# A change to a kernel

A Trainium2 kernel in raw Bass. Each change is traced through the code before it is run; then its result is given, and at the end why.

## The inputs

From the reference program:

~~~python
D_MODEL = 1024
BATCH = 1
SEQ = 512
DEPTH = 2
DA_HEADS = 4
DA_QK_DIM = 64
DA_V_DIM = 2 * DA_QK_DIM
DA_QK_WIDTH = DA_HEADS * 2 * DA_QK_DIM
DA_WIDTH = DA_HEADS * DA_V_DIM
ROPE_THETA = 500000.0
ROT_DIM = DA_QK_DIM // 4
Q_BLOCK = 128
HG_HEADS = 4
HG_K_DIM = 128
HG_V_DIM = 128
HG_K_WIDTH = HG_HEADS * HG_K_DIM
HG_V_WIDTH = HG_HEADS * HG_V_DIM
HG_CHUNK = 64
FFN_HIDDEN = -(-8 * D_MODEL // (3 * 256)) * 256
NORM_EPS = 1e-6
IN_SIZES = (DA_QK_WIDTH, DA_QK_WIDTH, DA_WIDTH,
            HG_K_WIDTH, HG_K_WIDTH, HG_K_WIDTH, HG_V_WIDTH, HG_V_WIDTH,
            D_MODEL, D_MODEL)
IN_WIDTH = sum(IN_SIZES)
D_MIX = D_MODEL
HEAD_DIM = 64
D_SC = D_MIX // 4
D_ATT = D_MIX // 2
D_CC = D_MIX // 4
N_Q_HEADS = D_ATT // HEAD_DIM
N_KV_HEADS = 2
GQA_GROUP = N_Q_HEADS // N_KV_HEADS
SC_WIDTH = 3
CC_WIDTH = 31
WINDOW = 128
BLOCK = 128
ROPE_THETA_2 = 10000.0
D_FF = 2816
LN_EPS = 1e-5
ALPHA = (2.0 * DEPTH) ** 0.25
BETA = (8.0 * DEPTH) ** -0.25
def setup_inputs(seed=0):
    out = dict(first_inputs(seed))
    for name, value in second_inputs(seed + 1).items():
        if name != "x":
            out[name + "_2"] = value
    return out
def setup_inputs(seed=0):
    import zlib
    import numpy as np
    out = dict(_drawn_inputs(seed))
    spreads = {}
    factors = {'da_norm': 4.342,
     'hg_norm': 6.102,
     'ffn_norm': 2.739,
     'attn_sink_2': 8.0,
     'cc_conv_b_2': 8.0,
     'cc_ln_g_2': 8.0,
     'cc_ln_b_2': 8.0}
    for name, (base, spread) in spreads.items():
        noise = np.random.default_rng([zlib.crc32(name.encode()), seed]).standard_normal(out[name].shape)
        drawn = base * np.exp(spread * noise) if base else spread * noise
        out[name] = __import__('jax').numpy.asarray(drawn.astype(out[name].dtype))
    for name, factor in factors.items():
        out[name] = (out[name] * factor).astype(out[name].dtype)
    return out
~~~

## The kernel

This version passes the check below. Parts that the changes do not touch are left out, as marked.

~~~python
import math
from contextlib import ExitStack
import numpy as np
import concourse.bass as bass
from concourse import mybir
FP = mybir.dt.float32
FR = mybir.dt.float32r
BF = mybir.dt.bfloat16
U8 = mybir.dt.uint8
I32 = mybir.dt.int32
ALU = mybir.AluOpType
ACT = mybir.ActivationFunctionType
AX = mybir.AxisListType
T = 512
# ... lines 15 to 20 stand in the diff
POOL_LO = (0, 1, 2, 3, 4)
POOL_MX = range(0, 16, 2)
EPS_RMS = 1e-6
EPS_LN = 1e-5
ALPHA = (2.0 * DEPTH) ** 0.25
BIG = 1e30
PCOL = {}
_n = 0
for _name, _k in (("attn_norm", 16), ("ffn_norm", 16), ("final_norm", 8), ("da_norm", 8), ("hg_norm", 8),
                  ("lb", 16), ("ln1", 32), ("ln2", 32), ("ln3", 32), ("sc_w", 12), ("cc_w", 124), ("cc_b", 4), ("cc_g", 4), ("cc_lb", 4),
# ... lines 31 to 54 left out
class Queue:
    def __init__(self, sem, lat=60.0):
        self.sem = sem
# ... lines 58 to 61 left out
    def do(self, fn, *after, sig=True, cost=70.0):
        waits = {}
        for s, v in flat(after):
            self.clock = max(self.clock, s.t[v])
            if self.seen.get(s, 0) < v:
                self.seen[s] = v
                waits[s] = v
        self.clock += cost
        self.ops.append((list(waits.items()), fn, self.sem if sig else None, 1))
        if sig:
            self.sem.n += 1
            self.sem.t[self.sem.n] = self.clock + self.lat
            return (self.sem, self.sem.n)
        return None
    def dma(self, out, in_, sem, *after):
        n = 1
        for d in out.shape:
            n *= d
        self.do(lambda e: e.dma_start(out, in_), *after, sig=False, cost=n * 4 / 350.0)
        w, fn, _, _ = self.ops[-1]
        self.ops[-1] = (w, fn, sem, 16)
        sem.n += 16
        sem.t[sem.n] = self.clock + 2000.0
        return (sem, sem.n)
    def last(self):
        return (self.sem, self.sem.n)
    def emit(self, e):
        for waits, fn, sem, inc in self.ops:
# ... lines 90 to 92 left out
            if sem is not None:
                ins.then_inc(sem.h, inc)
class Buf:
    def __init__(self, ap, free=None):
        self.ap = ap
        self.free = free if free is not None else []
class Ring:
    def __init__(self, bufs):
        self.all = list(bufs)
        self.q = list(bufs)
    def pop(self):
        b = min(self.q, key=lambda b: when(b.free))
        self.q.remove(b)
        return b
    def get(self):
        while not self.q:
            yield None
        return self.pop()
    def get2(self):
        while len(self.q) < 2:
            yield None
        return self.pop(), self.pop()
    def put(self, buf, *toks):
        buf.free = list(toks)
        self.q.append(buf)
    def renew(self, toks):
        assert len(self.q) == len(self.all), "a buffer is still out"
        for b in self.q:
            b.free = list(toks)
# ... lines 122 to 124 left out
        self.th = [None] * len(hi)
        self.tl = [None] * len(lo)
# ... lines 127 to 134 left out
def build_program(nc, a, stop=None):
    ctx = ExitStack()
    with ctx:
        P = Prog()
        nsem = [0]
        def sem():
            nsem[0] += 1
            return Sem(ctx.enter_context(nc.semaphore(f"s{nsem[0]}")))
        PE, AC, DV, PO = Queue(sem(), 200.0), Queue(sem()), Queue(sem()), Queue(sem())
        SP = Queue(sem())
        base = BASE
        names = [0]
        def at(off, cols, dt=FP, name=None):
            names[0] += 1
            t = nc.alloc_sbuf_tensor_at(f"{name or 'm'}_{names[0]}", [128, cols], dt, offset=base + off)
            return t
        KB = 1024
        off = [0]
        def take(nbytes):
            o = off[0]
            off[0] += (nbytes + 31) // 32 * 32
            assert off[0] <= LIMIT - base, (off[0], LIMIT - base)
            return o
        def here(cols, dt=FP, size=4, name=None):
            return at(take(cols * size), cols, dt, name)
# ... lines 160 to 166 stand in the diff
        nsink = here(16, name="nsink")
        M_off = take(8 * 1024)
        R = here(512, name="R")
        msk = here(7 * 128, U8, 1, name="msk")
        lbt = here(40, name="lbt")
# ... lines 172 to 182 stand in the diff
        wlo = [here(1024, FR, name="wlo") for _ in range(NR)]
        X_off = take(16 * KB)
        X = [at(X_off + 2 * KB * k, 512, name="X") for k in range(8)]
        Hh = [here(512, FR, name="Hh") for _ in range(8)]
        Hl = [here(512, FR, name="Hl") for _ in range(8)]
# ... lines 188 to 190 left out
        def big(kb, cols, dt=FP, size=4, name=None):
            o = int(kb * KB)
            assert o + cols * size <= BIGSZ, (name, kb, BIGSZ / KB)
            return at(B0 + o, cols, dt, name)
        ps = [ctx.enter_context(nc.psum_tensor(f"ps{i}", [128, 512], FP)) for i in range(8)]
        banks = Ring([Buf(ps[i]) for i in range(8)])
        def bank():
            while len(banks.q) < NS.reserve:
                yield None
            b = banks.pop()
            if when(b.free) > PE.clock:
                yield b.free
            return b
        def fence():
            return [PE.last(), AC.last(), DV.last(), PO.last()]
# ... lines 206 to 213 left out
        def act(out, in_, func, *after, bias=0.0, scale=1.0, accum=None):
            want = ACT_SET.get(func)
            n = cols_of(out)
            cost = 0.834 * n + (52 if in_psum(in_) else 93) + (93 if accum is not None else 0)
            if not isinstance(bias, float) or not isinstance(scale, float):
                cost += 93
            if want is not None and cur_set[0] != want:
                cur_set[0] = want
                AC.do(lambda e: e.preload_act_table_set(want), sig=False, cost=1283)
            if accum is None:
                return AC.do(lambda e: e.activation(out, in_, func, bias=bias, scale=scale), *after, cost=cost)
            return AC.do(lambda e: e.activation(out, in_, func, bias=bias, scale=scale, accum_out=accum), *after,
                         cost=cost)
        def tt(out, x, y, op, *after, q=None):
            n = cols_of(out)
            return (q or DV).do(lambda e: e.tensor_tensor(out, x, y, op), *after,
                                cost=68 + n * (2.26 if q is PO else 1.042))
        def ts(out, x, s1, s2, o1, o2, *after, q=None):
            n = cols_of(out)
            cost = 68 + n * (1.18 if q is PO else 1.042 if in_psum(x) else 0.521)
            if s2 is None:
                return (q or DV).do(lambda e: e.tensor_scalar(out, x, s1, None, o1), *after, cost=cost)
            return (q or DV).do(lambda e: e.tensor_scalar(out, x, s1, s2, o1, o2), *after, cost=cost)
        def stt(out, x, s, y, o1, o2, *after):
            n = cols_of(out)
            return DV.do(lambda e: e.scalar_tensor_tensor(out=out, in0=x, scalar=s, in1=y, op0=o1, op1=o2), *after,
                         cost=68 + 1.16 * n)
        def copy(out, x, *after):
            return DV.do(lambda e: e.tensor_copy(out, x), *after,
                         cost=68 + cols_of(out) * (1.042 if in_psum(x) else 0.521))
# ... lines 244 to 248 left out
        def mm(out, l, r, start, stop, *after, sig=False):
            n = cols_of(out)
            if l.dtype == FP:
                cost = max(4 * 0.4167 * n + 4, 213)
            elif l.dtype == FR:
                cost = 0.4167 * n + 3 if n >= 256 else 216
            else:
                cost = 0.4167 * n + 3
            return PE.do(lambda e: e.matmul(out, l, r, start=start, stop=stop), *after, sig=sig, cost=cost)
        def tr(out, x, *after, sig=False):
            return PE.do(lambda e: e.transpose(out, x, ident), *after, sig=sig, cost=110)
# ... lines 260 to 266 left out
        NS = State()
        NS.R_ready = False
        NS.ready = False
        NS.reserve = 3
        chunks = []
        s_raw = [sem() for _ in range(NR)]
# ... lines 273 to 294 left out
        first, side = [], []
# ... lines 296 to 312 left out
        def spawn(g, lst=None):
            lst = side if lst is None else lst
            lst.append([g, None])
            return lst[-1]
        def advance():
# ... lines 318 to 326 left out
            _, _, lst, ent = min(ents, key=lambda v: v[:2])
# ... lines 328 to 333 left out
        NS.stuck = 0
        NS.evacs = 0
        NS.evaced = 0
        jobs = []
        def job(chs, nb, evac, before=None):
# ... lines 339 to 351 left out
        def run_jobs():
            for ids, segs, nb, evac, before in jobs:
# ... lines 354 to 356 left out
                for c, sg in zip(ids, segs):
# ... lines 358 to 360 left out
                    for i, (k, A, kt, b, st, sp) in enumerate(sg):
# ... lines 362 to 374 left out
                        mm(out, wh, A.hi[kt], st, False, hi_tok[c], A.th[kt], free)
                        mm(out, wh, A.lo[kt], False, False, A.tl[kt])
                        done[c] = mm(out, wl, A.hi[kt], False, sp, lo_tok[c], sig=True)
                        A.rd[kt] = done[c]
                        A.nrd[kt] += 1
# ... lines 380 to 387 stand in the diff
        t_c = SP.dma(prm[:, :], a["prm"], s_c)
        t_c = SP.dma(cst[:, :], a["cst"], s_c)
        def early_loads():
            load(0)
            for k in range(8):
                SP.dma(X[k][:, :], a["xT"][:, 512 * k:512 * k + 512], s_x[k])
# ... lines 394 to 399 stand in the diff
            NS.t_q = SP.dma(wst[:, :], a["wmask"], s_p)
            NS.t_q = SP.dma(mst[:, :], a["msk"], s_p)
        def col(name, i, n=1):
            return prm[:, PCOL[name] + i:PCOL[name] + i + n]
# ... lines 404 to 410 stand in the diff
            t = tt(w0, lbraw[:, :, 0, :], lbraw[:, :, 1, :], ALU.max, t_c)
            t0 = tt(w1, lbraw[:, :, 0, :], w0, ALU.subtract, t)
            t1 = tt(w2, lbraw[:, :, 1, :], w0, ALU.subtract, t0)
# ... lines 414 to 446 left out
        def tables():
# ... lines 448 to 469 left out
            for rnd in range(2):
# ... lines 471 to 475 left out
                if rnd == 0:
                    t = stt(ang[:, :], n1[:, :], -d3, ang[:, :], ALU.mult, ALU.add, t)
            t = ts(ang[:, :], ang[:, :], 3.1415925, -3.1415925, ALU.min, ALU.max, t)
            t1 = act(S_t[:, :], ang[:, :], ACT.Sin, t, scale=col("rsgn", 0))
            t2 = act(m1[:, :], ang[:, :], ACT.Sin, t, scale=0.5)
            t2 = act(m1[:, :], m1[:, :], ACT.Square, t2)
            yield [t2]
# ... lines 483 to 503 stand in the diff
                t = mm(b.ap[:, j:j + 1], sq[:, 128 * j:128 * j + 128], ones[:, 0:1], True, True, t_sq, t_c,
                       b.free, sig=(j == 3))
            s = yield from st_ring.get()
            yield [t]
            t = ts(s.ap[:, 0:4], b.ap[:, 0:4], scale, eps, ALU.mult, ALU.add, t, s.free)
            banks.put(b, t)
            t = PO.do(lambda e: e.tensor_tensor(s.ap[:, 4:8], s.ap[:, 0:4], pm05[:, 0:4], ALU.pow), t, t_pm, cost=960)
# ... lines 511 to 517 stand in the diff
        pm05 = nlam[:, 4:8]
        t_pm = PO.do(lambda e: e.memset(pm05, -0.5))
        slot = []
        for s in range(2):
# ... lines 522 to 525 left out
            sl.q, sl.V, sl.bg = [big(20 * s + 14 + 2 * i, 512) for i in range(3)]
            slot.append(sl)
        AT_r = Ring([Buf(big(76, 2048)), Buf(at(M_off, 2048))])
# ... lines 529 to 535 stand in the diff
        gateR = [big(o, 512, FR) for o in g_off]
        oH = Acts([at(X_off + 2 * KB * h, 512, FR) for h in range(4)],
                  [at(X_off + 8 * KB + 2 * KB * h, 512, FR) for h in range(4)])
        oD = Acts([big(o, 512, FR) for o in (42, 20, 34, 36)], [big(76 + 2 * h, 512, FR) for h in range(4)])
        daQ = [big(2 * i, 512, FR) for i in range(2)]
        daK = [big(o, 512, FR) for o in (4, 6, 108)]
# ... lines 542 to 547 left out
        FT = Ring([Buf(big(o, 512)) for o in (88, 90, 98, 100, 102, 104, 106)])
        H = Acts([t[:, :] for t in Hh], [t[:, :] for t in Hl])
        HP = Acts(H.hi, H.lo)
# ... lines 551 to 556 left out
        def prep_x(k, gname, gi, tok, hfree, sfree):
            def g():
# ... lines 559 to 569 left out
                H.tl[k] = stt(H.lo[k], X[k][:, :], col(gname, gi), H.hi[k].bitcast(FP), ALU.mult, ALU.subtract,
                              th, hfree)
                H.th[k] = th
            H.th[k] = H.tl[k] = None
            if k == 7:
                NS.R_ready = False
# ... lines 576 to 582 stand in the diff
        class Head:
            pass
        def hg_gate(st, l, h, d, bk, tok):
# ... lines 586 to 634 left out
        def hg_main(st, l, h, prev):
# ... lines 636 to 694 left out
            tq = [tt(Q[:, 640 - 512 * d:1152 - 512 * d], q[:, :], E[:, 512 * d:512 * d + 512], ALU.mult, st.eg, st.q)
# ... lines 696 to 758 left out
            st.last_g = fence()
        def norm_out(b, t, gcol, extra, st, O, h, ofree):
            nb = yield from NB.get()
            yield [t]
            to = act(nb_o[:, :], b.ap[:, :], ACT.Copy, t, nb.free)
# ... lines 764 to 770 stand in the diff
                while st.bg is None:
                    yield None
                t = tt(nb_r[:, :], nb_r[:, :], extra[:, :], ALU.mult, t, st.bg)
            yield [t]
            th = act(O.hi[h], nb_r[:, :], ACT.Copy, t, ofree())
# ... lines 776 to 834 left out
        def da_block(st, l, qt):
            sm = yield from st_ring.get()
            mx, ng, su, r_ = (sm.ap[:, 2 * i:2 * i + 2] for i in range(4))
# ... lines 838 to 907 left out
        s_re = [sem() for _ in range(8)]
        s_sp = sem()
        scr = a["scr"]
        xtok = [(s_x[k], 16) for k in range(8)]
        def w1(name, l, n):
            return a[name][l, n]
        def in_job(l, n, evac, before=None):
            job([(a["win1"][l, n], 1024, [(k, H, k, 0, k == 0, k == 7) for k in range(8)])], 1, evac, before)
        def first_block(l):
# ... lines 917 to 1054 left out
            for n in range(8):
                def ev(b, t, n=n):
                    def g():
                        x_ = yield from TMP.get()
                        y_ = yield from TMP.get()
# ... lines 1060 to 1091 left out
        def up_job(w, j, fix, ev, bef=None):
            A = HP if fix and j < NFIX else H
            if fix and j in (POOL_MX if fix[0] == 'ln1' else POOL_LO):
                on_pool.add(len(chunks))
            job([(w, 1024, [(k, A, k, 0, k == 0, k == 7) for k in range(8)])], 1, ev, bef)
        def ffn(gu, dn, acc, useR, before=None, fix=None):
            for n in range(22):
                s_ = {}
# ... lines 1100 to 1107 stand in the diff
                        if useR:
                            t1 = tt(x_.ap[:, :], b[0].ap[:, :], R[:, :], ALU.mult, t, NS.tR, x_.free)
                            banks.put(b[0], t1)
                            yield [t1]
                            s["t"] = act(x_.ap[:, :], x_.ap[:, :], ACT.Silu, t1)
                        else:
                            s["t"] = act(x_.ap[:, :], b[0].ap[:, :], ACT.Silu, t, x_.free)
                            banks.put(b[0], s["t"])
                        s["g"] = x_
                    spawn(g())
                def ev_U(b, t, s=s_, n=n):
# ... lines 1119 to 1132 stand in the diff
                            t1 = tt(y_.ap[:, :], y_.ap[:, :], x_.ap[:, :], ALU.mult, t1, s["t"])
                        else:
                            t1 = tt(y_.ap[:, :], b[0].ap[:, :], x_.ap[:, :], ALU.mult, t, s["t"], y_.free)
                            banks.put(b[0], t1)
                        FT.put(x_, t1)
# ... lines 1138 to 1165 left out
        def ffn_a(l):
            def acc(n, b, t):
                xtok[n] = tt(X[n][:, :], X[n][:, :], b.ap[:, :], ALU.add, t, xtok[n])
                banks.put(b, xtok[n])
                if l == 0:
                    prep_x(n, "attn_norm", 8 * (l + 1) + n, xtok[n], NS.hfree, NS.sfree)
                    NS.spill.append(SP.dma(scr[:, 512 * n:512 * n + 512], X[n][:, :], s_sp, xtok[n]))
                else:
# ... lines 1174 to 1182 stand in the diff
            H.reset()
            HP.reset()
            NS.sfree = fence()
# ... lines 1186 to 1212 stand in the diff
                    LN.s1 = PO.do(lambda e: e.tensor_copy(L_s1[:, :], X[0][:, :]), t, NS.sfree, cost=1830)
# ... lines 1214 to 1225 stand in the diff
            spawn(g(), first)
            if n == 7:
                spawn(ln_finish(name, l, 4.0 * EPS_LN if name != "ln2" else EPS_LN, final), first)
        def ln_finish(name, l, eps, final):
            while LN.n != 8:
# ... lines 1231 to 1276 stand in the diff
            yield [HP.rd[k], xtok[k]]
            th = act(H.hi[k], X[k][:, :], ACT.Copy, xtok[k], HP.rd[k])
# ... lines 1279 to 1288 stand in the diff
            i = NORMS.index(norm)
            base = 4 * NFIX * (i % 3)
            f = [FX.f]
# ... lines 1292 to 1298 stand in the diff
                    t = SP.dma(z.ap[:, :], a["wfix"][i, j, :, 512 * hf:512 * hf + 512], s_fx[k], z.free)
                    yield [t, tg]
                    b = yield from bank()
# ... lines 1302 to 1312 left out
            v = fxt[:, base:base + 4 * NFIX].rearrange("p (j h c) -> p j h c", h=2, c=2)
            fx_tok[norm] = tt(v[:, :, 0, :], v[:, :, 0, :], v[:, :, 1, :], ALU.add, t1)
        def fixed(norm, j, b, t, ring, two=None):
            i = NORMS.index(norm)
# ... lines 1317 to 1334 stand in the diff
            begins = which == 1 and l == 0
            def acc(n, b, t):
                ln_acc(n, b, t, 2.0 * ALPHA, nm, l, stop == f"b{l}{nm}" or (which == 2 and l == 1))
# ... lines 1338 to 1360 left out
        q2 = [[big(32 + 4 * i + 2 * j, 512, FR) for j in range(2)] for i in range(4)]
        k2 = [big(o, 512, FR) for o in (48, 50, 103)]
        v2 = [big(52 + 2 * j, 512) for j in range(2)]
        e2 = Ring([Buf(big(56 + 1.5 * i, 384)) for i in range(4)])
        w2 = Ring([Buf(big(62 + 1.5 * i, 384)) for i in range(4)])
        p2 = Ring([Buf((big(68 + 3 * i, 384), big(69.5 + 3 * i, 384))) for i in range(2)])
        up = [big(74 + 2.25 * i, 542) for i in range(4)]
        cacc = [big(83 + 2 * i, 512) for i in range(2)]
# ... lines 1369 to 1375 stand in the diff
        def mixer_b(l):
            M = State()
            def before():
                f = fence()
# ... lines 1380 to 1382 left out
                tz = []
# ... lines 1384 to 1388 left out
                if l == 0:
                    SP.dma(C2[:, :], a["tab2"][:, 0:512], s_tb, f)
                    NS.ttab = SP.dma(S2[:, :], a["tab2"][:, 512:1024], s_tb, f)
            def rope2(b, tok, f, dst, out, j=NFIX):
                if j < NFIX:
                    while H.tl[7] is None:
# ... lines 1395 to 1401 stand in the diff
                t2 = swap(w.ap[:, :], x_[:, :], 16, t, w.free)
                t3 = tt(z.ap[:, :], x_[:, :], C2[:, :], ALU.mult, t, t2, NS.ttab, z.free)
                if j >= NFIX:
# ... lines 1405 to 1411 left out
                TM2.put(z, tl)
                out[:] = tl
            def ev_k(b, t):
                M.k = []
# ... lines 1416 to 1422 stand in the diff
                    TM2.put(z, t2)
                    yield [t2]
                    hv = lambda x_, i: x_[:, :].rearrange("p (j h c) -> p j h c", j=4, h=2)[:, :, i, :]
                    t0 = act(hv(v2[0], 0), hv(s_.ap, 0), ACT.Copy, t2, M.tz)
                    t1 = act(hv(v2[1], 1), hv(s_.ap, 1), ACT.Copy, t2, M.tz)
# ... lines 1428 to 1431 left out
            def unit(p, qt):
# ... lines 1433 to 1435 left out
                mx, ng, su, r_ = (sm.ap[:, 2 * i:2 * i + 2] for i in range(4))
# ... lines 1437 to 1450 left out
                for c, (b, t) in enumerate(bs):
                    yield [t]
                    tm = reduce_max(mx[:, c:c + 1], b.ap[:, 0:nk], t, sm.free)
# ... lines 1454 to 1477 left out
                for c in range(2):
                    yield [ws[c][1]]
                    b = yield from bank()
                    for j in range(k1 - k0):
                        s_ = slice(128 * j, 128 * j + 128)
# ... lines 1483 to 1491 left out
                for c in range(2):
                    for j in range(k1 - k0):
                        t = mm(b.ap[:, 0:128], v2[c][:, 128 * (k0 + j):128 * (k0 + j) + 128],
                               pt.ap[c][:, 128 * j:128 * j + 128], n_ == 0, n_ == 2 * (k1 - k0) - 1, tp, M.v, b.free,
                               sig=(n_ == 2 * (k1 - k0) - 1))
# ... lines 1497 to 1523 left out
            def ev_q(b, t, p):
                spawn(rope2(b[0], t, split_q, q2[p], M.q[p], 2 if p == 0 else NFIX))
                if p == 0:
                    MX.reset()
                    spawn(units())
# ... lines 1529 to 1536 stand in the diff
                        banks.put(b[0], t1)
                    M.sg[i] = (z, t1)
                spawn(g())
            def ev_a(b, t, i):
                def g():
                    while M.sg[i] is None:
# ... lines 1543 to 1550 stand in the diff
                        banks.put(b[0], t1)
                    TM2.put(z, t1)
                    yield from conv(i, t1)
# ... lines 1554 to 1581 left out
            def cc_norm():
# ... lines 1583 to 1595 left out
                z = yield from TM2.get()
                t0 = act(c_sq[:, :], cacc[0][:, :], ACT.Square, td[0], M.f)
                t1 = act(z.ap[:, :], cacc[1][:, :], ACT.Square, td[1], z.free)
                yield [t1]
# ... lines 1600 to 1606 stand in the diff
                yield td
                for i in range(2):
                    td[i] = act(cacc[i][:, :], cacc[i][:, :], ACT.Silu, td[i], scale=col("cc_g", 2 * l + i),
                                bias=col("cc_lb", 2 * l + i))
# ... lines 1611 to 1623 left out
            def ev_h(b, t, i):
                def g():
                    while M.sc[i] is None:
                        yield None
                    z, tz = M.sc[i]
# ... lines 1629 to 1638 left out
            def ev_b(b, t, i):
                def g():
                    while M.sd[i] is None:
                        yield None
                    z, tz = M.sd[i]
# ... lines 1644 to 1689 left out
        s_o = sem()
# ... lines 1691 to 1694 left out
        def _(e):
# ... lines 1696 to 1698 left out
        def _(e):
            AC.emit(e)
        @block.vector
        def _(e):
            DV.emit(e)
        @block.gpsimd
        def _(e):
            PO.emit(e)
        @block.tensor
        def _(e):
# ... lines 1709 to 1713 left out
def host(inputs):
# ... lines 1715 to 1725 left out
    sg = np.ones((128, 1), np.float32)
    for c in range(2):
        sg[64 * c:64 * c + 8, 0] = -1.0
# ... lines 1729 to 1734 stand in the diff
    for n in (128, 64, 32, 16, 8, 4, 2):
        ms.append((j // n == t // n) & ((j % n < n // 2) != (t % n < n // 2)))
    msk = np.concatenate(ms, axis=1).astype(np.float32)
    c8 = lambda w: np.ascontiguousarray(w.reshape(2, 8, 128, -1, 128).transpose(0, 3, 2, 1, 4)).reshape(2, -1, 128, 1024)
# ... lines 1739 to 1755 left out
    wm = np.concatenate([np.where(t < j, -1e30, 0.0), np.where(t > j, -1e30, 0.0), np.zeros((128, 128))],
                        axis=1).astype(np.float32)
# ... lines 1758 to 1765 left out
    first = [10, 11, 6, 14, 12, 15, 13][:NFIX]
# ... lines 1767 to 1770 left out
    gbr = np.stack([np.concatenate([f(n + "_g_2")[l], f(n + "_b_2")[l]]) for n, l in
                    (("ln1", 0), ("ln2", 0), ("ln3", 0), ("ln1", 1), ("ln2", 1))])
    x = f("x")[0]
    arr = {
        "wfix": np.ascontiguousarray(wfix), "gb": np.ascontiguousarray(gbr),
        "xT": np.ascontiguousarray(x.T.reshape(8, 128, 512).transpose(1, 0, 2)).reshape(128, 4096),
# ... lines 1777 to 1783 stand in the diff
        "sink": np.ascontiguousarray(f("attn_sink_2").reshape(1, 16)), "wmask": wm, "tab2": tab2,
        "wgu2": wgu1, "wd2": dn(f("ffn1_w_down_2")),
        "wgu3": wgu2, "wd3": dn(f("ffn2_w_down_2")),
# ... lines 1787 to 1801 left out
~~~

## The check

Each version is built for the chip and then run in the instruction-level simulator with its race detector on. The run must end, and the outputs must be finite and agree with the reference within bounds. A version can fail by a data race, a semaphore race, a deadlock, NaN or inf, wrong values, a read of memory that it has not written, or a refusal by the build. The simulator fills memory that was never written with NaN and refuses most reads of bytes that still belong to an earlier tile.

## Change 1, to the kernel above

~~~diff
--- before.py
+++ after.py
@@ -15,6 +15,8 @@
 NFIX = 4
 DEPTH = 2
 HOLD = 2
+LN_PRE = ()
+LN_ADD = (2, 5, 7)
 NPO = 20
 LN_DV = ((6, 7), (7,))
 LN_DV2 = ((1, 2, 3, 4, 5, 7), (7,))
@@ -160,7 +162,6 @@
         prm = here(NPRM, name="prm")
         cst = here(256, name="cst")
         ident, ones = cst[:, 0:128], cst[:, 128:256]
-        onesr = here(128, FR, name="onesr")
         identb = here(128, BF, 2, name="identb")
         wmask = here(256, BF, 2, name="wmask")
         sink = here(16, name="sink")
@@ -172,11 +173,11 @@
         nlam = here(8, name="nlam")
         small = here(64, name="small")
         fxt = here(12 * NFIX, name="fxt")
-        here4 = [(here(4, FR)[:, :], here(4, FR)[:, :]) for _ in range(2)]
+        here8 = [here(8, FR) for _ in range(2)]
+        rows = here(128, FR, name="rows")
         tabs = [here(512, name=f"tab{i}") for i in range(4)]
         C_t, S_t, RC, RS = tabs
-        D2_off = take(2048)
-        D2 = at(D2_off, 512, FR, "D2")
+        selr = here(512, FR, name="selr")
         NR = 3
         raw = [here(1024, name="raw") for _ in range(NR)]
         whi = [here(1024, FR, name="whi") for _ in range(NR)]
@@ -380,8 +381,10 @@
                 tok = done[ids[-1]]
                 spawn(evac_gen(evac, bks, tok, NS.evacs), first)
                 NS.evacs += 1
+        s_sl = sem()
         s_c, s_x, s_p, s_q = sem(), [sem() for _ in range(8)], sem(), sem()
         mst = big(20, 896, name="mst")
+        selst = big(106, 512, name="selst")
         posi = big(8, 512, I32, name="posi")
         lamv = big(10, 512, name="lamv")
         wst = big(18, 384, name="wst")
@@ -394,6 +397,7 @@
                 if k == 3:
                     load(1)
             load(2)
+            NS.t_sl = SP.dma(selst[0:8, :], a["sel"], s_sl)
             NS.t_q = SP.dma(posi[:, :], a["pos"].broadcast_to([128, 512]), s_p)
             NS.t_q = SP.dma(lamv[:, :], a["lam"].broadcast_to([128, 512]), s_p)
             NS.t_q = SP.dma(sink[:, :], a["sink"].broadcast_to([128, 16]), s_p)
@@ -404,7 +408,8 @@
         def setup():
             yield [t_c]
             NS.t_wm = [act(identb[:, :], ident, ACT.Copy, t_c)]
-            NS.t_or = act(onesr[:, :], ones, ACT.Copy, t_c)
+            yield [NS.t_sl]
+            NS.t_sel = act(selr[0:8, :], selst[0:8, :], ACT.Copy, NS.t_sl)
             lbraw = prm[:, PCOL["lb"]:PCOL["lb"] + 16].rearrange("p (d l h) -> p d l h", d=2, l=2)
             sc8 = lambda i: lbt[:, 8 * i:8 * i + 8].rearrange("p (d h) -> p d h", d=2)
             w0, w1, w2 = [sc8(i) for i in range(3)]
@@ -483,21 +488,24 @@
             t = ts(C_t[:, :], m1[:, :], -2.0, 1.0, ALU.mult, ALU.add, t2)
             NS.t_tab = [t1, t]
         st_ring = Ring([Buf(small[:, 8 * i:8 * i + 8]) for i in range(1, 7)])
-        rr_ring = Ring([Buf(here4[i]) for i in range(2)])
-        def spread(r, rr, D, b, t, Dfree):
-            th = act(rr.ap[0], r, ACT.Copy, t, rr.free)
-            tl = tt(rr.ap[1], r, rr.ap[0].bitcast(FP), ALU.subtract, t, th, rr.free)
-            ds = []
-            for i in range(2):
-                d = tt(D[i].rearrange("p (j c) -> p j c", j=4), ident[:, None, :].broadcast_to([128, 4, 128]),
-                       rr.ap[i].bitcast(FP)[:, :, None].broadcast_to([128, 4, 128]), ALU.mult, th, tl, t_c, Dfree)
-                ds.append(d)
-            rr_ring.put(rr, d)
-            yield ds
-            for i in range(2):
-                t = mm(b.ap[:, :], onesr[:, :], D[i], i == 0, i == 1, ds, NS.t_or, b.free, sig=(i == 1))
-            return t
-        def rstd(sq, t_sq, scale, eps, D, Dfree, out):
+        rr_ring = Ring([Buf(here8[i]) for i in range(2)])
+        def spread(r, rr, b, t):
+            th = act(rr.ap[:, 0:4], r, ACT.Copy, t, rr.free)
+            tl = tt(rr.ap[:, 4:8], r, rr.ap[:, 0:4].bitcast(FP), ALU.subtract, t, th, rr.free)
+            yield [tl]
+            rw = yield from row_ring.get()
+            t = tr(b.ap[0:8, 0:128], rr.ap[:, :].bitcast(FP), th, tl, b.free, t_c, sig=True)
+            rr_ring.put(rr, t)
+            yield [t]
+            t = act(rw.ap, b.ap[0:8, 0:128], ACT.Copy, t, rw.free)
+            yield [t]
+            for j in range(4):
+                c_ = slice(128 * j, 128 * j + 128)
+                t1 = mm(b.ap[:, c_], selr[0:8, c_], rw.ap, True, True, t, NS.t_sel, sig=(j == 3))
+            row_ring.put(rw, t1)
+            return t1
+        row_ring = Ring([Buf(rows[0:8, :])])
+        def rstd(sq, t_sq, scale, eps, out):
             yield [t_sq]
             b = yield from bank()
             for j in range(4):
@@ -511,7 +519,7 @@
             yield [t]
             rr = yield from rr_ring.get()
             b = yield from bank()
-            t = yield from spread(s.ap[:, 4:8], rr, D, b, t, Dfree)
+            t = yield from spread(s.ap[:, 4:8], rr, b, t)
             st_ring.put(s, t)
             out["bank"], out["tok"] = b, t
             yield [t]
@@ -529,7 +537,6 @@
         KQ = Ring([Buf((big(60 + 4 * i, 512), big(62 + 4 * i, 512))) for i in range(4)])
         TMP = Ring([Buf(big(84 + 2 * i, 512)) for i in range(4)])
         nb_o, nb_sq, nb_r = [big(92 + 2 * i, 512) for i in (0, 1, 3)]
-        nb_D = [big(96, 512, FR)[:, :], D2[:, :]]
         NB = Ring([Buf(None)])
         g_off = [100, 102, 104, 106, 64, 66, 68, 70, 72, 74, 22, 24, 26, 28, 30, 32]
         gate = [big(o, 512) for o in g_off]
@@ -576,7 +583,7 @@
             spawn(g(), first)
         def make_R(scale, eps):
             o = {}
-            yield from rstd(nb_o, NS.t, scale, eps, nb_D, fence(), o)
+            yield from rstd(nb_o, NS.t, scale, eps, o)
             NS.tR = act(R[:, :], o["bank"].ap[:, :], ACT.Copy, o["tok"], fence())
             banks.put(o["bank"], NS.tR)
             NS.R_ready = True
@@ -764,7 +771,7 @@
             banks.put(b, to)
             tq = act(nb_sq[:, :], nb_o[:, :], ACT.Square, to)
             o = {}
-            yield from rstd(nb_sq, tq, 1.0 / 128.0, EPS_RMS, nb_D, nb.free, o)
+            yield from rstd(nb_sq, tq, 1.0 / 128.0, EPS_RMS, o)
             t = stt(nb_r[:, :], nb_o[:, :], gcol, o["bank"].ap[:, :], ALU.mult, ALU.mult, o["tok"], NS.t_lam)
             banks.put(o["bank"], t)
             if extra is not None:
@@ -1100,8 +1107,9 @@
                 def ev_G(b, t, s=s_, n=n):
                     def g():
                         if fix and 2 * n < NFIX:
-                            x_, t1 = yield from fixed(fix, 2 * n, b[0], t, FT)
-                            s["t"] = act(x_.ap[:, :], x_.ap[:, :], ACT.Silu, t1)
+                            x_, t1, wb = yield from fixed(fix, 2 * n, b[0], t, FT)
+                            yield [t1]
+                            s["t"] = act(x_.ap[:, :], x_.ap[:, :], ACT.Silu, t1, bias=wb)
                             s["g"] = x_
                             return
                         x_ = yield from FT.get()
@@ -1119,14 +1127,14 @@
                     def g():
                         isfix = fix and 2 * n + 1 < NFIX
                         if isfix:
-                            y_, t1 = yield from fixed(fix, 2 * n + 1, b[0], t, FT)
+                            y_, t1, wb = yield from fixed(fix, 2 * n + 1, b[0], t, FT)
                         else:
                             y_ = yield from FT.get()
                         while "g" not in s:
                             yield None
                         x_ = s["g"]
                         if isfix:
-                            t1 = tt(y_.ap[:, :], y_.ap[:, :], x_.ap[:, :], ALU.mult, t1, s["t"])
+                            t1 = stt(y_.ap[:, :], y_.ap[:, :], wb, x_.ap[:, :], ALU.add, ALU.mult, t1, s["t"])
                         elif useR:
                             t1 = tt(y_.ap[:, :], b[0].ap[:, :], R[:, :], ALU.mult, t, NS.tR, y_.free)
                             banks.put(b[0], t1)
@@ -1174,9 +1182,7 @@
                     prep_x(n, "final_norm", n, xtok[n], NS.hfree, NS.sfree)
             ffn(lambda n, u: a["wgu1"][l, 2 * n + u], lambda n: a["wd1"][l, n], acc, True)
         L_m0, L_s1, L_s2, L_sq = [at(M_off + 2048 * i, 512) for i in range(4)]
-        L_r = [at(M_off + 2048 * i, 512, FR)[:, :] for i in range(4)]
-        L_DR, L_DC = [L_r[0], L_r[3]], [L_r[1], L_r[2]]
-        L_C = RC
+        L_M = RC
         LN = State()
         def ln_start():
             NS.hfree = PE.last()
@@ -1186,27 +1192,43 @@
             LN.m0 = LN.s1 = LN.s2 = None
             LN.n = 0
         def ln_acc(n, b, t, scale, name, l, final):
-            t = stt(X[n][:, :], X[n][:, :], scale, b.ap[:, :], ALU.mult, ALU.add, t, xtok[n])
-            banks.put(b, t)
-            xtok[n] = t
             if n == 7:
                 NS.R_ready = False
+            if n == 0:
+                t = stt(X[0][:, :], X[0][:, :], scale, b.ap[:, :], ALU.mult, ALU.add, t, xtok[0])
+                banks.put(b, t)
+                LN.pre = [None] * 8
+            def early():
+                for k in range(1, 8):
+                    xtok[k] = tt(X[k][:, :], X[k][:, :], L_m0[:, :], ALU.subtract, xtok[k], LN.m0,
+                                 q=PO if k in LN_PRE else DV)
+                    LN.pre[k] = xtok[k]
+                    yield [xtok[k]]
             def g(t=t):
                 if n == 0:
                     yield [t]
                     s_ = yield from bank()
                     t1 = mm(s_.ap[:, :], ones, X[0][:, :], True, True, t, s_.free, sig=True)
                     yield [t1]
-                    LN.m0 = act(L_m0[:, :], s_.ap[:, :], ACT.Copy, t1, NS.sfree, scale=1.0 / 128.0)
+                    LN.m0 = act(L_m0[:, :], s_.ap[:, :], ACT.Copy, t1, NS.sfree, scale=1.0 / (128.0 * scale))
                     banks.put(s_, LN.m0)
+                    yield [LN.m0]
+                    spawn(early(), first)
+                    t = stt(X[0][:, :], L_m0[:, :], -scale, X[0][:, :], ALU.mult, ALU.add, t, LN.m0)
+                else:
+                    while LN.pre[n] is None:
+                        yield None
+                    yield [LN.pre[n]]
+                    t = stt(X[n][:, :], X[n][:, :], scale, b.ap[:, :], ALU.mult, ALU.add, t, LN.pre[n])
+                    banks.put(b, t)
+                xtok[n] = t
                 while LN.n != n:
                     yield None
-                yield [LN.m0]
-                t = tt(X[n][:, :], X[n][:, :], L_m0[:, :], ALU.subtract, t, LN.m0)
-                xtok[n] = t
                 yield [t]
                 on_dv = LN_DV2 if name == "ln2" else LN_DV
                 q1, q2 = (DV if n in on_dv[i] else PO for i in range(2))
+                if n and n == 7:
+                    t1 = act(L_sq[:, :], X[n][:, :], ACT.Square, t, LN.s2, NS.sfree)
                 if not final:
                     th = act(H.hi[n], X[n][:, :], ACT.Copy, t, NS.hfree, scale=col(name, 16 * l + 2 * n))
                 if n == 0:
@@ -1214,12 +1236,16 @@
                     LN.s2 = act(L_s2[:, :], X[0][:, :], ACT.Square, t, NS.sfree)
                 else:
                     LN.s1 = tt(L_s1[:, :], L_s1[:, :], X[n][:, :], ALU.add, t, LN.s1, q=q1)
-                    t1 = act(L_sq[:, :], X[n][:, :], ACT.Square, t, LN.s2, NS.sfree)
+                    if n < 7:
+                        t1 = act(L_sq[:, :], X[n][:, :], ACT.Square, t, LN.s2, NS.sfree)
+                if n == 7:
+                    yield [t1]
+                    LN.s2 = tt(L_s2[:, :], L_s2[:, :], L_sq[:, :], ALU.add, t1, LN.s2, q=q2)
                 if not final:
                     HP.tl[n] = stt(H.lo[n], X[n][:, :], col(name, 16 * l + 2 * n), H.hi[n].bitcast(FP),
                                    ALU.mult, ALU.subtract, th, NS.hfree)
                     HP.th[n] = th
-                if n:
+                if 0 < n < 7:
                     yield [t1]
                     LN.s2 = tt(L_s2[:, :], L_s2[:, :], L_sq[:, :], ALU.add, t1, LN.s2, q=q2)
                 LN.n += 1
@@ -1231,46 +1257,64 @@
                 yield None
             yield [LN.s1, LN.s2]
             b = yield from bank()
+            tst = []
             for i, (S_, ts_) in enumerate(((L_s1, LN.s1), (L_s2, LN.s2))):
                 for j in range(4):
                     t = mm(b.ap[:, 4 * i + j:4 * i + j + 1], S_[:, 128 * j:128 * j + 128], ones[:, 0:1], True, True,
-                           ts_, b.free, sig=(i == 1 and j == 3))
+                           ts_, b.free, sig=(j == 3))
+                tst.append(t)
             sa = yield from st_ring.get()
             sb_ = yield from st_ring.get()
+            yield [tst[0]]
+            md, v, r_, q_ = sa.ap[:, 0:4], sa.ap[:, 4:8], sb_.ap[:, 0:4], sb_.ap[:, 4:8]
+            tm = ts(md, b.ap[:, 0:4], -1.0 / 1024.0, None, ALU.mult, None, tst[0], sa.free)
+            t1 = tt(q_, md, md, ALU.mult, tm, sb_.free)
+            t2 = ts(v, b.ap[:, 4:8], 1.0 / 1024.0, eps, ALU.mult, ALU.add, tst[1], sa.free)
+            banks.put(b, t2)
+            t2 = tt(v, v, q_, ALU.subtract, t1, t2)
+            t = PO.do(lambda e: e.tensor_tensor(r_, v, pm05[:, 0:4], ALU.pow), t2, t_pm, sb_.free, cost=960)
+            rr = yield from rr_ring.get()
+            bm = yield from bank()
+            tM = yield from spread(md, rr, bm, tm)
+            yield [tM]
+            LN.tM = act(L_M[:, :], bm.ap[:, :], ACT.Copy, tM, NS.sfree)
+            banks.put(bm, LN.tM)
+            xr = [LN.s1, LN.s2]
+            def add_mean():
+                for k in range(8):
+                    yield [LN.tM]
+                    xtok[k] = tt(X[k][:, :], X[k][:, :], L_M[:, :], ALU.add, LN.tM, xtok[k], xr, HP.tl[k], HP.th[k],
+                                 q=PO if k in LN_ADD else DV)
+                    LN.am[k] = xtok[k]
+            LN.am = [None] * 8
+            spawn(add_mean(), first)
             yield [t]
-            md, v, r_, c_ = sa.ap[:, 0:4], sa.ap[:, 4:8], sb_.ap[:, 0:4], sb_.ap[:, 4:8]
-            t1 = ts(md, b.ap[:, 0:4], 1.0 / 1024.0, None, ALU.mult, None, t, sa.free)
-            t2 = ts(v, b.ap[:, 4:8], 1.0 / 1024.0, eps, ALU.mult, ALU.add, t)
-            banks.put(b, t2)
-            t1 = tt(c_, md, md, ALU.mult, t1, sb_.free)
-            t2 = tt(v, v, c_, ALU.subtract, t1, t2)
-            t = PO.do(lambda e: e.tensor_tensor(r_, v, pm05[:, 0:4], ALU.pow), t2, t_pm, cost=960)
-            yield [t]
-            tc = stt(c_, md, -1.0, r_, ALU.mult, ALU.mult, t)
-            f = [NS.sfree, LN.s1, LN.s2, t]
             rr = yield from rr_ring.get()
             br = yield from bank()
-            tR = yield from spread(r_, rr, L_DR, br, t, f)
-            rr = yield from rr_ring.get()
-            bc = yield from bank()
+            tR = yield from spread(r_, rr, br, t)
+            st_ring.put(sa, tR)
+            st_ring.put(sb_, tR)
+            yield [tR]
             NS.tR = act(R[:, :], br.ap[:, :], ACT.Copy, tR, NS.sfree)
             banks.put(br, NS.tR)
-            tC = yield from spread(c_, rr, L_DC, bc, tc, f)
-            st_ring.put(sa, tC)
-            st_ring.put(sb_, tC)
-            yield [tC]
-            LN.tC = act(L_C[:, :], bc.ap[:, :], ACT.Copy, tC, NS.sfree)
-            banks.put(bc, LN.tC)
             NS.R_ready = True
-            yield [LN.tC]
+            yield [NS.tR]
             for k in range(8):
+                while LN.am[k] is None:
+                    yield None
                 gcol, bcol = col(name, 16 * l + 2 * k), col(name, 16 * l + 2 * k + 1)
-                t = tt(X[k][:, :], X[k][:, :], R[:, :], ALU.mult, NS.tR, xtok[k], LN.s1, LN.s2, HP.tl[k], HP.th[k])
-                t = tt(X[k][:, :], X[k][:, :], L_C[:, :], ALU.add, t, LN.tC, q=PO if k % 2 else DV)
-                yield [t]
-                xtok[k] = act(X[k][:, :], X[k][:, :], ACT.Identity, t, scale=gcol, bias=bcol)
                 if not final:
+                    t = tt(X[k][:, :], X[k][:, :], R[:, :], ALU.mult, NS.tR, xtok[k])
+                    yield [t]
+                    xtok[k] = act(X[k][:, :], X[k][:, :], ACT.Identity, t, scale=gcol, bias=bcol)
                     spawn(true_h(k), first)
+                    continue
+                t = tt(X[k][:, :], X[k][:, :], R[:, :], ALU.mult, NS.tR, xtok[k], q=PO if k in (2, 5) else DV)
+                if k in (1, 4, 6):
+                    xtok[k] = ts(X[k][:, :], X[k][:, :], gcol, bcol, ALU.mult, ALU.add, t)
+                else:
+                    yield [t]
+                    xtok[k] = act(X[k][:, :], X[k][:, :], ACT.Identity, t, scale=gcol, bias=bcol)
         def true_h(k):
             while HP.nrd[k] < NFIX:
                 yield None
@@ -1279,10 +1323,10 @@
             yield [th]
             H.tl[k] = tt(H.lo[k], X[k][:, :], H.hi[k].bitcast(FP), ALU.subtract, th, HP.rd[k])
             H.th[k] = th
-        FX = Ring([Buf(big(96, 512)), Buf(big(108, 512)), Buf(at(D2_off, 512))])
+        FX = Ring([Buf(big(96, 512)), Buf(big(108, 512))])
         FXG = [big(92, 512), big(94, 512)]
         NORMS = [("ln1", 0), ("ln2", 0), ("ln3", 0), ("ln1", 1), ("ln2", 1)]
-        s_fx = [sem() for _ in range(4)]
+        s_fx = [sem() for _ in range(3)]
         fx_tok = {}
         fx_read = [[] for _ in range(3)]
         def weight_sums(norm):
@@ -1292,7 +1336,7 @@
             for hf in range(2):
                 for p in range(2):
                     tg = SP.dma(FXG[p][:, :], a["gb"][i, 1024 * p + 512 * hf:1024 * p + 512 * hf + 512]
-                                .unsqueeze(0).broadcast_to([128, 512]), s_fx[3], f)
+                                .unsqueeze(0).broadcast_to([128, 512]), s_fx[2], f)
                 for j in range(NFIX):
                     z = yield from FX.get()
                     k = FX.all.index(z)
@@ -1317,18 +1361,12 @@
             c = 4 * NFIX * (i % 3) + 4 * j
             while H.tl[7] is None:
                 yield None
-            z, u = two if two else (yield from ring.get2())
-            t1 = tt(z.ap[:, :], b.ap[:, :], R[:, :], ALU.mult, t, NS.tR, z.free)
+            z = two if two else (yield from ring.get())
+            t1 = stt(z.ap[:, :], L_M[:, :], fxt[:, c:c + 1], b.ap[:, :], ALU.mult, ALU.add, t, LN.tM, fx_tok[norm], z.free)
             banks.put(b, t1)
-            t2 = act(u.ap[:, :], L_C[:, :], ACT.Identity, LN.tC, fx_tok[norm], u.free,
-                     scale=fxt[:, c:c + 1], bias=fxt[:, c + 1:c + 2])
-            yield [t2]
-            fx_read[i % 3] = fx_read[i % 3][-NFIX + 1:] + [t2]
-            t1 = tt(z.ap[:, :], z.ap[:, :], u.ap[:, :], ALU.add, t1, t2)
-            if not two:
-                ring.put(u, t1)
-            yield [t1]
-            return z, t1
+            fx_read[i % 3] = fx_read[i % 3][-NFIX + 1:] + [t1]
+            t1 = tt(z.ap[:, :], z.ap[:, :], R[:, :], ALU.mult, t1, NS.tR)
+            return z, t1, fxt[:, c + 1:c + 2]
         def ffn_b(l, which):
             gu, dn = a[f"wgu{which + 1}"], a[f"wd{which + 1}"]
             nm = "ln1" if which == 1 else "ln3"
@@ -1369,7 +1407,7 @@
         cpo = [big(87 + 2 * i, 512) for i in range(2)]
         cpr = Ring([Buf(big(91 + 2 * i, 512)) for i in range(2)])
         TM2 = Ring([Buf(big(o, 512)) for o in (95, 97, 99, 101, 105, 107)])
-        c_sq, c_D, c_mu = L_s1, [L_r[0], L_r[3]], L_s2
+        c_sq, c_mu = L_s1, L_s2
         CN = Ring([Buf(RS)])
         C2, S2 = C_t, S_t
         s_tb = sem()
@@ -1395,7 +1433,8 @@
                         yield None
                 z, w = yield from TM2.get2()
                 if j < NFIX:
-                    _, t = yield from fixed(("ln1", l), j, b, tok, TM2, (z, w))
+                    _, t, wb = yield from fixed(("ln1", l), j, b, tok, TM2, z)
+                    t = ts(z.ap[:, :], z.ap[:, :], wb, None, ALU.add, None, t)
                     x_ = z.ap
                 else:
                     x_, t = b.ap, tok
@@ -1416,7 +1455,10 @@
                 spawn(rope2(b[0], t, split_k, k2, M.k, 0))
             def ev_v(b, t):
                 def g():
-                    z, t1 = yield from fixed(("ln1", l), 1, b[0], t, TM2)
+                    z, t1, wb = yield from fixed(("ln1", l), 1, b[0], t, TM2)
+                    yield [t1]
+                    t1 = act(z.ap[:, :], z.ap[:, :], ACT.Identity, t1, bias=wb)
+                    yield [t1]
                     s_ = yield from bank()
                     for j in range(4):
                         t2 = tr(s_.ap[:, 128 * j:128 * j + 128], z.ap[:, 128 * j:128 * j + 128], t1, s_.free, sig=(j == 3))
@@ -1529,8 +1571,9 @@
             def ev_sig(b, t, i):
                 def g():
                     if 3 + 2 * i < NFIX:
-                        z, t1 = yield from fixed(("ln1", l), 3 + 2 * i, b[0], t, TM2)
-                        t1 = act(z.ap[:, :], z.ap[:, :], ACT.Sigmoid, t1)
+                        z, t1, wb = yield from fixed(("ln1", l), 3 + 2 * i, b[0], t, TM2)
+                        yield [t1]
+                        t1 = act(z.ap[:, :], z.ap[:, :], ACT.Sigmoid, t1, bias=wb)
                     else:
                         z = yield from TM2.get()
                         t1 = act(z.ap[:, :], b[0].ap[:, :], ACT.Sigmoid, t, z.free)
@@ -1543,8 +1586,8 @@
                         yield None
                     z, tz = M.sg[i]
                     if 4 + 2 * i < NFIX:
-                        y, t1 = yield from fixed(("ln1", l), 4 + 2 * i, b[0], t, TM2)
-                        t1 = tt(up[i][:, 15:527], y.ap[:, :], z.ap[:, :], ALU.mult, t1, tz, M.tz)
+                        y, t1, wb = yield from fixed(("ln1", l), 4 + 2 * i, b[0], t, TM2)
+                        t1 = stt(up[i][:, 15:527], y.ap[:, :], wb, z.ap[:, :], ALU.add, ALU.mult, t1, tz, M.tz)
                         TM2.put(y, t1)
                     else:
                         t1 = tt(up[i][:, 15:527], b[0].ap[:, :], z.ap[:, :], ALU.mult, t, tz, M.tz)
@@ -1600,7 +1643,7 @@
                 tq = tt(c_sq[:, :], c_sq[:, :], z.ap[:, :], ALU.add, t0, t1)
                 TM2.put(z, tq)
                 o = {}
-                yield from rstd(c_sq, tq, 1.0 / 256.0, EPS_LN, c_D, M.f, o)
+                yield from rstd(c_sq, tq, 1.0 / 256.0, EPS_LN, o)
                 for i in range(2):
                     td[i] = tt(cacc[i][:, :], cacc[i][:, :], o["bank"].ap[:, :], ALU.mult, o["tok"], td[i])
                 banks.put(o["bank"], td[1])
@@ -1729,6 +1772,7 @@
     prm = np.concatenate(cols + [iv, sg], axis=1)
     assert prm.shape[1] == NPRM, (prm.shape, NPRM)
     cst = np.concatenate([np.eye(128, dtype=np.float32), np.ones((128, 128), np.float32)], axis=1)
+    sel = np.repeat(np.tile(np.eye(4, dtype=np.float32), (2, 1)), 128, axis=1)
     j = np.arange(128)[:, None]
     t = np.arange(128)[None, :]
     ms = []
@@ -1777,7 +1821,7 @@
         "pos": np.ascontiguousarray(f("positions")).astype(np.int32, copy=False),
         "prm": np.ascontiguousarray(prm),
         "lam": np.ascontiguousarray(f("da_lambda").reshape(1, 512)),
-        "cst": np.ascontiguousarray(cst), "msk": np.ascontiguousarray(msk),
+        "cst": np.ascontiguousarray(cst), "sel": sel, "msk": np.ascontiguousarray(msk),
         "win1": c8(f("w_in")),
         "wab": np.ascontiguousarray(np.concatenate([c4(f("w_a")), c4(f("w_b"))], axis=3)).reshape(2, 8, 128, 1024),
         "wo": c8(f("w_o")), "wgu1": gu(f("w_gate"), f("w_up")), "wd1": dn(f("w_down")),
~~~

### Trace

1. The diff, hunk by hunk.
- Constants `LN_PRE`, `LN_ADD`: engine choice for new X updates.
- `onesr`, `here4`, `D2` removed; `here8` (2×8 FR), `rows` (128 FR), `selr` (512 FR) added.
- New semaphore `s_sl`, staging `selst = big(106, 512)`, one DMA into `selst[0:8]`.
- `setup`: `selr` written by an ACT copy, token `NS.t_sel`.
- `spread` rewritten: hi/lo into `rr`, PE transpose into `b.ap[0:8, 0:128]`, ACT copy to `rows`, four K=8 matmuls; `row_ring` of one buffer; `rstd` loses `D`, `Dfree` in all callers.
- `fixed` returns a bias column `wb`; six callers apply it.
- `L_C` becomes `L_M`, both `RC`.
- `ln_acc`: `L_m0` subtracted before the accumulate in `early()`; Square reordered for n=7.
- `ln_finish`: split PE signals `tst[0]`, `tst[1]`; negative mean; `add_mean()`; new final branch.
- `FX` 3→2 buffers, `s_fx` 4→3.
- Host: array `sel`.

2. Space. Removed 512+64+2048 bytes, added 64+512+2048: equal.

3. `sel` path. `eye(4)` tiled (2,1) is [8,4], repeated 128 gives [8,512], matching `selst[0:8, :]`. `sel[k, 128j+m]` is 1 for k=j and k=j+4. `s_sl` carries one DMA, so 16 means landed. `selst` at 106 KB shares bytes with `FT` entry 106, `g_off[3]` and `TM2`; the first use of those is in left-out lines.

4. `spread` values. `rr[:, 0:4]` is hi, `rr[:, 4:8]` is lo; the transpose gives `rows[k, t]` of shape [8,128]. Matmul j has lhsT `selr[0:8, c_]` and rhs `rows`, so `out[m, t] = rows[j, t] + rows[j+4, t]`, the statistic of token 128j+t on all partitions. Operands are FR in SBUF, output fp32 PSUM. Each matmul has start and stop; the Trainium skill, PSUM — Partial Sum Buffer, states that `first_mm` clears bits and not data, so columns 0:128 survive j=1..3.

5. `spread` ordering. `tr` waits `th`, `tl`, `b.free`. The ACT copy waits the transpose and `rw.free`. The matmuls overwrite columns 0:128 only after the copy token `t`. `rr` is freed with the transpose token, `rw` with `t1` of j=3. `rw` is put back in the same generator with no further ring request, so one buffer cannot cycle. The removed `Dfree` guarded only the D buffers. Closed.

6. `ln_acc` arithmetic. New X[0] = scale·X0 + b − scale·(mean/scale); X[n] = scale·(Xn − mean/scale) + b. Both equal the old scale·X + b − mean. For n=3, `early` writes X[3] after `xtok[3]` and `LN.m0`, and the `stt` waits `LN.pre[3]` and the matmul token `t`. X[0] is rewritten after `LN.m0`, which follows the ones-matmul that read it. For n=7, Square waits `LN.s2`; `LN.n == 7` is reached after the n=6 add that read `L_sq`. Does `early` overwrite X[k] under a previous `true_h` reader? Its ACT copy `th` precedes `H.tl[k]`, matmuls on H consumed both, and `LN.m0` descends from a later PE token. Chained.

7. `fixed` arithmetic. Old: b·R + (−md·r)·ws + wb. New: (b + L_M·ws)·R + wb with `L_M` = −mean. Same value. `add_mean` gives X − mean, then ·R, ·g + b, as before. The callers add `wb` in Silu, Sigmoid, Identity, `ts` or `stt` in the right place. `scale`/`bias` columns are fp32 [128,1] in SBUF; the `stt` has one PSUM input. `LN.tM` and `NS.tR` are set before `H.tl[7]`. `add_mean` on PO touches only SBUF and waits `xr`, `HP.tl[k]`, `HP.th[k]`.

8. `fx_read` now records only the first `stt`; `wb` is read later on ACT. The slot `i % 3` is rewritten three norms later; the waits there are left out.

9. `FX`: `k` is 0 or 1, `s_fx[2]` is the gb semaphore. No index collides.

10. The statistics bank in `ln_finish`. Eight matmuls write one bank `b`: i=0 columns 0..3, i=1 columns 4..7, all 128 partitions. Signals fall on column 3 (`tst[0]`, PE count n) and column 7 (`tst[1]`, n+1). The new read is `tm = ts(md, b.ap[:, 0:4], ..., tst[0], sa.free)`. Is it ordered after the writes of columns 4..7? Its waits are PE ≥ n and `sa.free`. `sa.free` comes from `st_ring.put` of an earlier user. The ring requests can yield, but the ring holds six buffers and `pop` takes the one freed earliest, so its token predates these matmuls. Could DV have seen n+1 already? PE count n+1 was created just above; between it and `tm` lie `yield [tst[0]]` and the ring gets, and another generator would need, in that gap, a DV wait that covers a later PE token, directly or through another engine's wait. The fix jobs on HP can issue such matmuls, but their evacuation in `fixed` loops on `H.tl[7] is None` before any DV instruction. Nothing printed supplies the wait. The i=1 matmuls wait only `LN.s2` and `b.free`, never `tm`. The old code signalled once, at `i == 1 and j == 3`, and both reads waited on it; that wait is gone for `md`.

11. Is a disjoint-column overlap harmless? The Trainium skill, PSUM — Partial Sum Buffer, states that two engines on one bank and quadrant collide even on disjoint columns, that colliding reads return wrong data, and that PSUM is to be guarded by bank and not by address. DVE reads columns 0..3 as soon as n is posted while TensorE writes columns 4..7 of the same bank on the same quadrants. Raw Bass adds no wait. This is an unordered PE write against a DVE read in one bank, met at the first `ln_finish` (ln1, layer 0) and at every later one. `t2` waits `tst[1]` and frees the bank correctly.

12. Remaining places. The `pow` on PO writes `r_` after `t2` and `sb_.free`. `q_` is written after `tm`, `v` after `tst[1]`. `sa`, `sb_` are freed with `tR`; the `md` spread read `md` before `tM`, earlier on PE than `tR`. `L_M` is written after `NS.sfree`. In the final branch `xtok[k]` is the `add_mean` token once `LN.am[k]` is set. Bank pressure: evacuations 1..7 hold banks until `LN.pre[n]`, while n=0 needs one more through `bank()`; how many banks `run_jobs` may hold is left out.

13. Weighing. Values, shapes, space and the `spread` chain close. The missing order in step 10 lies in the instruction streams on every schedule, so a bank-level conflict between `tm` and the column 4..7 matmuls ranks first. An overlap of `selst` with early users of 106 KB would also be a race, and a bank shortage in `ln_acc` is only possible. The forecast is a data race on that PSUM bank; a pass needs a detector that tracks bytes alone.

Verdict before the run: it fails with a data race (chance of passing: 27 in 100).

### Result

The version failed with a data race.

~~~text
PsumBankConflict: PSUM bank conflict (core 0): DVE READ(ps3) and the earlier PE WRITE(ps3) both use PSUM bank 3, partitions 0-31, and nothing orders them: the earlier instruction is PE instruction #8811 and engine DVE is only synchronized with PE instructions through #8807.
Prior Instruction I-23724 :  PE Matmult out=[dt.float32@ps3_set+7:[[512, 128], [1, 1]]] in=[dt.float32@cst_2_50_set+128:[[256, 128], [1, 1]], dt.float32@m_204_252_set+384:[[512, 128], [1, 128]]] start_tensor_calc=True stop_tensor_calc=True tile_size=(128, 128) tile_position=(0, 0)  update:S[s1]++1
Current Instruction I-10461 : DVE TensorScalarPtr wait:S[s1]>=2904 out=[dt.float32@small_11_59_set+48:[[64, 128], [1, 4]]] in=[dt.float32@ps3_set:[[512, 128], [1, 4]], -0.0009765625] op0=AluOpType.mult reverse0=False op1=AluOpType.bypass reverse1=False apply_transpose=False is_tensor_scalar_addr=False is_scalar_tensor_tensor=False is_tensor_tensor_scan=False negate_second_output=False  update:S[s3]++1
~~~

## Trying a fix

Steps 10 and 11 found this: `tm`, waiting `s1>=2904`, covers PE only through #8807, while #8811 writes `ps3` column 7. The repair tried here orders `tm` after `tst[1]`; waiting there takes no extra bank. No other printed bank read shows the slip.

~~~diff
--- before.py
+++ after.py
@@ -1266,7 +1266,7 @@
             sa = yield from st_ring.get()
             sb_ = yield from st_ring.get()
-            yield [tst[0]]
+            yield [tst[1]]
             md, v, r_, q_ = sa.ap[:, 0:4], sa.ap[:, 4:8], sb_.ap[:, 0:4], sb_.ap[:, 4:8]
-            tm = ts(md, b.ap[:, 0:4], -1.0 / 1024.0, None, ALU.mult, None, tst[0], sa.free)
+            tm = ts(md, b.ap[:, 0:4], -1.0 / 1024.0, None, ALU.mult, None, tst[1], sa.free)
             t1 = tt(q_, md, md, ALU.mult, tm, sb_.free)
             t2 = ts(v, b.ap[:, 4:8], 1.0 / 1024.0, eps, ALU.mult, ALU.add, tst[1], sa.free)
~~~

The token `tst[1]` belongs to the last matmul into the bank, so both statistics reads now follow all eight writes, and the bank is still freed with the later DVE token. No space, bank or semaphore is added. The remaining risk is a fault that the first one hid, in the `selst` overlap at 106 KB, the reuse of `fxt` or the new updates of `X`. Those orders appear closed where printed, so a pass is likely. Chance of passing: 84 in 100.

The patched version passed the check.

The run confirms that `tm` waiting on `tst[1]` removes the conflict, and this cures the fault; the patched version was not run on a chip. It gives up the overlap of `tm` with the `L_s2` matmuls. The signal behind `tst[0]` remains, with no wait on it. The estimate also rests on left-out lines: the first use of 106 KB and the waits before `fxt` is rewritten are not printed. No run tested those hunks alone.

## Why change 1 failed

The deciding rule comes from the Trainium skill, PSUM — Partial Sum Buffer: two engines on one bank and quadrant collide even on disjoint columns. The same matmuls stand in the passing kernel, where `sig=(i == 1 and j == 3)` made both reads wait for column 7.

By that page, a chip would raise `PSUM_COLLISION` and could read a wrong mean whenever the two accesses overlap in time (not run).

The trace in hindsight. Steps 10 and 11 decided it, with the right pair and the right rule.

Step 2 is false: "Removed 512+64+2048 bytes ... equal". `take` rounds to 32 bytes, so the four `here4` tiles held 128. Removed is 2688 and added 2624, so 64 bytes fewer.

Step 11's "first `ln_finish` (ln1, layer 0)" is likely; the message does not name the call.

The result settles step 13's doubt: the detector tracks banks, not bytes alone.

Steps 3, 6, 8 and 12 rested partly on left-out lines. The patched version leaves `selst`, the `fx_read` line and `ln_acc` as they were, and the check passed with them. That pass reports no fault there, but it does not supply the orders that those steps left open. Step 8 is also incomplete: `wb` is read later on DVE too, by the `stt` in `ev_U` and the `ts` in `rope2`.

To carry over. In raw Bass, when a change adds an earlier signal to a run of matmuls so that a reader starts sooner, check whether the remaining matmuls write the same PSUM bank and quadrant. Disjoint columns do not protect the read. Either the read is ordered after the last of those writes, or the remaining matmuls are ordered after the read, or the two use different banks or different quadrants.
